# A change to a kernel

A Trainium2 kernel in raw Bass for eight cores. Each change is traced through the code before it is run; then its result is given, and at the end why.

## The inputs

From the reference program:

~~~python
D_MODEL = 1024
BATCH = 8
SEQ = 2048
DEPTH = 1
DEC_BATCH = 128
DEC_SEQ = 8
PAST_LEN = 16384
D_MIX = D_MODEL
POOL_WIDTH = D_MIX // 4
POOL_WINDOWS = (2, 4, 8, 16)
POOL_GROUP = POOL_WIDTH // len(POOL_WINDOWS)
POOL_HIST = max(POOL_WINDOWS) - 1
HGRN_WIDTH = D_MIX // 2
HGRN_EXPAND = 128
HGRN_HEADS = HGRN_WIDTH // HGRN_EXPAND
HGRN_DK = HGRN_EXPAND
HGRN_DV = HGRN_WIDTH // HGRN_HEADS
HGRN_FDIM = HGRN_HEADS * HGRN_DK
HGRN_CHUNK = 64
XATTN_WIDTH = D_MIX - POOL_WIDTH - HGRN_WIDTH
XATTN_HEADS = 4
XATTN_DH = XATTN_WIDTH // XATTN_HEADS
N_MEM = 256
D_FF = 2816
CONV_W = 3
EPS = 1e-6
SPLITS = (POOL_WIDTH,
          POOL_WIDTH + HGRN_FDIM,
          POOL_WIDTH + 2 * HGRN_FDIM,
          POOL_WIDTH + 2 * HGRN_FDIM + HGRN_WIDTH,
          POOL_WIDTH + 2 * HGRN_FDIM + 2 * HGRN_WIDTH)
D_IN = POOL_WIDTH + 2 * HGRN_FDIM + 2 * HGRN_WIDTH + XATTN_WIDTH
def setup_inputs(seed: int = 0) -> dict:
    key = jax.random.key(seed)
    ks = jax.random.split(key, 32)
    nrm = lambda k, shape, s: jax.random.normal(k, shape, jnp.float32) * s
    return {
        "x_prompt": nrm(ks[0], (BATCH, SEQ, D_MODEL), 1.0),
        "x_sample": nrm(ks[1], (DEC_BATCH, DEC_SEQ, D_MODEL), 1.0),
        "mem_prompt": nrm(ks[2], (BATCH, N_MEM, D_MODEL), 1.0),
        "state_pool": nrm(ks[3], (DEPTH, DEC_BATCH, POOL_HIST, POOL_WIDTH), 1.0),
        "state_hgrn": nrm(ks[4], (DEPTH, DEC_BATCH, HGRN_HEADS, HGRN_DK, HGRN_DV), 0.5),
        "state_conv": nrm(ks[5], (DEPTH, DEC_BATCH, CONV_W - 1, D_FF), 1.0),
        "cache_mem_k": nrm(ks[6], (DEPTH, DEC_BATCH, N_MEM, XATTN_HEADS, XATTN_DH), 1.0),
        "cache_mem_v": nrm(ks[7], (DEPTH, DEC_BATCH, N_MEM, XATTN_HEADS, XATTN_DH), 1.0),
        "ln1_g": 1.0 + nrm(ks[8], (DEPTH, D_MODEL), 0.02),
        "w_in": nrm(ks[9], (DEPTH, D_MODEL, D_IN), D_MODEL ** -0.5),
        "pool_w": nrm(ks[10], (DEPTH, len(POOL_WINDOWS), POOL_GROUP, POOL_GROUP), POOL_GROUP ** -0.5),
        "pool_scale": 1.0 + nrm(ks[11], (DEPTH, POOL_WIDTH), 0.02),
        "hgrn_lb_logits": nrm(ks[12], (DEPTH + 1, HGRN_FDIM), 0.1),
        "hgrn_onorm_g": 1.0 + nrm(ks[13], (DEPTH, HGRN_WIDTH), 0.02),
        "mem_norm_g": 1.0 + nrm(ks[14], (DEPTH, D_MODEL), 0.02),
        "w_mem_kv": nrm(ks[15], (DEPTH, D_MODEL, 2 * XATTN_WIDTH), D_MODEL ** -0.5),
        "w_out": nrm(ks[16], (DEPTH, D_MIX, D_MODEL), D_MIX ** -0.5),
        "ln2_g": 1.0 + nrm(ks[17], (DEPTH, D_MODEL), 0.02),
        "w_up": nrm(ks[18], (DEPTH, D_MODEL, 2 * D_FF), D_MODEL ** -0.5),
        "conv_w": nrm(ks[19], (DEPTH, CONV_W, D_FF), CONV_W ** -0.5),
        "conv_b": nrm(ks[20], (DEPTH, D_FF), 0.02),
        "w_down": nrm(ks[21], (DEPTH, D_FF, D_MODEL), D_FF ** -0.5),
        "lnf_g": 1.0 + nrm(ks[22], (D_MODEL,), 0.02),
    }
~~~

## The kernel

This version passes the check below. Parts that the changes do not touch are left out, as marked.

~~~python
import numpy as np
from contextlib import ExitStack
import concourse.bass as bass
import concourse.mybir as mybir
from concourse.bass_utils import run_bass_kernel_spmd
F32, BF16 = mybir.dt.float32, mybir.dt.bfloat16
AF = mybir.ActivationFunctionType
ALU = mybir.AluOpType
EPS = 1e-6
def make_consts():
    c = np.zeros((128, 576), np.float32)
    c[:, 0:128] = np.eye(128, dtype=np.float32)
# ... lines 13 to 29 left out
    def tick(self, *event):
        self.n += self.step
        assert event not in self.at, (self.name, event)
        self.at[event] = self.n
        return self.sem
# ... lines 35 to 39 left out
    def wait_ge(self, point):
        signal, value = point
        if self.passed.get(signal.name, 0) < value:
            self.passed[signal.name] = value
            self.e.wait_ge(signal.sem, value)
# ... lines 45 to 47 left out
    def of(self, *event):
        return self.tiles[self.counted.get(event, 0)]
class Rotation:
    def __init__(self, banks, ids):
        self.banks, self.ids, self.n = banks, ids, 0
    def take(self, pe, event, freed_by):
        b = self.ids[self.n % len(self.ids)]
        self.n += 1
        if b in self.banks.freed:
            pe.wait_ge(self.banks.freed[b])
        self.banks.freed[b] = freed_by
        self.banks.at[event] = b
        return self.banks.tiles[b]
# ... lines 61 to 75 left out
def program(nc, counted, counts):
# ... lines 77 to 93 left out
    with ExitStack() as es:
# ... lines 95 to 98 left out
        banks = Banks([es.enter_context(nc.psum_tensor("ps%d" % i, [128, 512], F32)) for i in range(8)], counted.get("banks", {}))
        all_banks = Rotation(banks, list(range(8)))
        ffn_banks = Rotation(banks, [0, 1, 2, 3])
        score_bank, key_bank, state_bank, long_bank = (Rotation(banks, [i]) for i in (4, 5, 6, 7))
        mix_banks = Rotation(banks, [0, 1, 2, 3, 4, 5])
# ... lines 104 to 135 left out
        qAT = U("qAT", [128, 4, 512], BF16); kAT = U("kAT", [128, 4, 512], BF16); kAk = U("kAk", [128, 4, 512], BF16); vtk = U("vtk", [128, 4, 512], BF16)
# ... lines 137 to 152 left out
        s_kAT = Q("s_kAT", [128, 4, 128], BF16); s_qAT = Q("s_qAT", [128, 4, 128], BF16); s_kAk = Q("s_kAk", [128, 512], BF16); s_vtk = Q("s_vtk", [128, 512], BF16)
# ... lines 154 to 204 left out
        in_mm, in_set, v_mm, vtk_set = sig('in_mm'), sig('in_set'), sig('v_mm'), sig('vtk_set')
        pool_dve, pool_mm, pool_set, u_tail = sig('pool_dve'), sig('pool_mm'), sig('pool_set'), sig('u_tail')
        pp_T, pp_set, d_opp = sig('pp_T'), sig('pp_set'), sig('d_opp', 16)
        k1_set, lnf_set, scan_set, ex_set, decay_set = sig('k1_set'), sig('lnf_set'), sig('scan_set'), sig('ex_set'), sig('decay_set')
        kA_T, kAk_set, sc_mm, pt_set, o_mm = sig('kA_T'), sig('kAk_set'), sig('sc_mm'), sig('pt_set'), sig('o_mm')
        z_mm, sf_set, sb_set, d_ohp = sig('z_mm'), sig('sf_set'), sig('sb_set'), sig('d_ohp', 16)
# ... lines 211 to 233 left out
        ahead = [[('n1', t + 1, s) for s in range(4)] for t in range(3)] + [[('n1', 4, 0)] + [('n2', 0, s) for s in range(3)]]
# ... lines 235 to 251 left out
        def pe_norm(of, t, s, rotation):
            pb = rotation.take(pe, ('hb', of, t, s), hT_set(of, t, s))[:].bitcast(BF16)
            hb = hbs[norm_no[(of, t, s)] % 2]
            pe.wait_ge(hb_set(of, t, s))
            for kk in range(8):
                ins = pe.e.transpose(out=pb[:, kk * 128:(kk + 1) * 128], in_=hb[:, kk * 128:(kk + 1) * 128], identity=idb[:])
            ins.then_inc(hb_T.tick(of, t, s), 1)
        def pe_in(t, j):
            p = all_banks.take(pe, ('in', t, j), in_set(t, j))
            for kk in range(8):
                ins = pe.e.matmul(p[:, :], lhsT=win[:, kk, j * 128:(j + 1) * 128], rhs=hT[:, kk, :], start=(kk == 0), stop=(kk == 7))
            ins.then_inc(in_mm.tick(t, j), 1)
        def pe_in_tile(t):
            pe.wait_ge(hT_set('n1', t, 3))
# ... lines 266 to 271 stand in the diff
            pe.wait_ge(d_win[1](0))
            for j in (6, 7, 8, 9):
                pe_in(t, j)
            pe.wait_ge(d_win[2](0))
            for s in range(4):
                p = all_banks.take(pe, ('v', t, s), vtk_set(t, s))
                for kk in range(8):
                    ins = pe.e.matmul(p[:, :], lhsT=hT[:, kk, s * 128:(s + 1) * 128], rhs=win[:, kk, 1280:1792], start=(kk == 0), stop=(kk == 7))
                ins.then_inc(v_mm.tick(t, s), 1)
# ... lines 281 to 287 left out
        def pe_start():
            for s in range(2):
                pe_norm('mem', 0, s, all_banks)
            pe.wait_ge(d_sc(0))
            for g in range(2):
                p = all_banks.take(pe, ('ah', g), ah_set(g))
                for j in range(16 * g, min(22, 16 * g + 16)):
                    ins = pe.e.transpose(out=p[:, (j % 16) * 32:(j % 16 + 1) * 32], in_=cst_tok[0:32, j * 128:(j + 1) * 128], identity=cst[0:32, 0:32])
                ins.then_inc(ah_T.tick(g), 1)
        def pe_in_sample():
            pe.wait_ge(hT_set('n1', 4, 0))
            for group, j0, n in (('u', 0, 2), ('q', 2, 4), ('f', 6, 4), ('g', 14, 4), ('qx', 18, 2)):
                p = all_banks.take(pe, ('in', 4, group), in_set(4, group))
                for j in range(j0, j0 + n):
# ... lines 302 to 307 stand in the diff
            ins.then_inc(v_mm.tick(4, 0), 1)
        def pe_memory():
            pe.wait_ge(d_wkv(0)); pe.wait_ge(hT_set('mem', 0, 1))
            w = wkv[:]
            for s in range(2):
                p = all_banks.take(pe, ('kv', s), v_set(s))
                for kk in range(8):
                    ins = pe.e.matmul(p[:, :], lhsT=hTm[:, kk, s * 128:(s + 1) * 128], rhs=w[:, kk, :], start=(kk == 0), stop=(kk == 7))
                ins.then_inc(kv_mm.tick(s), 1)
            for j in range(2):
                p = all_banks.take(pe, ('kt', j), kt_set(j))
# ... lines 319 to 321 left out
        def pe_pool(t, c):
            p = mix_banks.take(pe, ('pool', t, c), pool_set(t, c))
            pe.wait_ge(d_wbd(3)); pe.wait_ge(pool_dve(t, c, 'd'))
            pe.e.matmul(p[:, :], lhsT=wbd[:, c, :], rhs=dT[:, c, :], start=True, stop=True).then_inc(pool_mm.tick(t, c), 1)
        def pe_attn_scores(t, pr):
            pe.wait_ge(kt_set(1)); pe.wait_ge(in_set(t, 18 + pr))
            for hh in range(2):
                rows = slice(hh * 64, hh * 64 + 64)
                for mc in range(2):
                    p = mix_banks.take(pe, ('as', t, pr, hh, mc), pta_set(t, pr, hh, mc))
                    pe.e.matmul(p[:, :], lhsT=KT[rows, pr, mc * 128:(mc + 1) * 128], rhs=qxT[rows, pr, :], start=True, stop=True).then_inc(as_mm.tick(t, pr, hh, mc), 1)
        def pe_attn_out(t, pr):
            pO = mix_banks.take(pe, ('ao', t, pr), mixa_set(t, pr))
            pD = mix_banks.take(pe, ('ad', t, pr), ar_set(t, pr, 0))
            pe.wait_ge(v_set(1)); pe.wait_ge(pta_set(t, pr, 1, 1))
            for hh in range(2):
                h = pr * 2 + hh
                rows = slice(hh * 64, hh * 64 + 64)
                for mc in range(2):
                    pe.e.matmul(pO[rows, :], lhsT=Vb[:, mc, h * 64:(h + 1) * 64], rhs=PTa[:, hh, mc, :], start=(mc == 0), stop=(mc == 1))
                for mc in range(2):
                    ins = pe.e.matmul(pD[rows, :], lhsT=onesb[:, 0:64], rhs=PTa[:, hh, mc, :], start=(mc == 0), stop=(mc == 1))
            ins.then_inc(ao_mm.tick(t, pr), 1)
        def pe_katr(t, c2):
            pb = mix_banks.take(pe, ('kA', t, c2), kAk_set(t, c2))[:].bitcast(BF16)
            pe.wait_ge(decay_set(t, 3))
            for cc in (2 * c2, 2 * c2 + 1):
                for h in range(4):
                    o = (cc % 2) * 512 + h * 128
                    ins = pe.e.transpose(out=pb[:, o:o + 128], in_=kAT[:, h, cc * 128:(cc + 1) * 128], identity=idb[:])
            ins.then_inc(kA_T.tick(t, c2), 1)
        def pe_chunk_scores(t, cc):
            cs = slice(cc * 128, (cc + 1) * 128)
            pS = mix_banks.take(pe, ('sc', t, cc), pt_set(t, cc))
            pe.wait_ge(decay_set(t, 3))
            for h in range(4):
                ins = pe.e.matmul(pS[:, h * 128:(h + 1) * 128], lhsT=kAT[:, h, cs], rhs=qAT[:, h, cs], start=True, stop=True)
            ins.then_inc(sc_mm.tick(t, cc), 1)
        def pe_chunk_state(t, cc):
            pZ = mix_banks.take(pe, ('z', t, cc), sf_set(t, cc, 0))
            pe.wait_ge(kAk_set(t, cc // 2)); pe.wait_ge(vtk_set(t, cc))
            for h in range(4):
                hs = slice(h * 128, (h + 1) * 128)
                ins = pe.e.matmul(pZ[:, hs], lhsT=kAk[:, cc, hs], rhs=vtk[:, cc, hs], start=True, stop=True)
            ins.then_inc(z_mm.tick(t, cc), 1)
        def pe_chunk_out(t, cc):
            n = 4 * t + cc
            cs = slice(cc * 128, (cc + 1) * 128)
            pO = o_banks.take(pe, ('o', t, cc), t1_set(t, cc))
            pe.wait_ge(pt_set(t, cc)); pe.wait_ge(sb_set(n - 1) if n else consts_set('state'))
            for h in range(4):
                hs = slice(h * 128, (h + 1) * 128)
                pe.e.matmul(pO[:, hs], lhsT=vtk[:, cc, hs], rhs=PT[cc % 2][:, h, :], start=True, stop=False)
                ins = pe.e.matmul(pO[:, hs], lhsT=Sb[(n + 1) % 2][:, h, :], rhs=qAT[:, h, cs], start=False, stop=True)
            ins.then_inc(o_mm.tick(t, cc), 1)
        def pe_onorm(t, cc):
            p = mix_banks.take(pe, ('on', t, cc), onr_set(t, cc, 0))
            pe.wait_ge(osq_set(t, cc))
            pe.e.matmul(p[:, :], lhsT=onesb[:], rhs=osq[cc % 2][:], start=True, stop=True).then_inc(on_mm.tick(t, cc), 1)
        def pe_out(t, s, c):
            if t < 0:
                return
            p = mix_banks.take(pe, ('out', t, s, c), xo_set(t, s, c))
            pe.wait_ge(d_wout(0)); pe.wait_ge(pool_set(t, 1)); pe.wait_ge(mixh_set(t, s)); pe.wait_ge(mixa_set(t, 1))
            for kk in range(8):
# ... lines 387 to 428 stand in the diff
            for hh in range(2):
                for c in range(2):
                    o = (hh * 2 + c) * 120
                    ins = pe.e.transpose(out=p[:, o:o + 120], in_=sp_tok[0:120, hh, c * 128:(c + 1) * 128], identity=cst[0:120, 0:120])
            ins.then_inc(sp_T.tick(0), 1)
        def pe_sample_keys(g):
            pb = key_bank.take(pe, ('ks', g), kts_set(g))[:].bitcast(BF16)
# ... lines 436 to 442 left out
        def pe_sample_scores(g):
            g8 = g // 4
            if g % 4 == 0:
                score_bank.take(pe, ('ss', g8), pts_set(g8, 1))
            p = banks.tiles[banks.at[('ss', g8)]]
            pe.wait_ge(kts_set(g)); pe.wait_ge(in_set(4, 'qx'))
# ... lines 449 to 458 left out
        def pe_sample_attn(g):
            if g == 0:
                key_bank.take(pe, ('ao', 4, 0), mixa_set(4, 1))
# ... lines 462 to 478 left out
        def pe_sample_pool():
            p = score_bank.take(pe, ('pool', 4), pool_set(4, 1))
# ... lines 481 to 483 left out
        def pe_sample_pool_rows():
            pe.wait_ge(xpc_set(0))
            p = score_bank.take(pe, ('po',), spo_set(1))
# ... lines 487 to 491 left out
        def pe_sample_chunk():
            pb = score_bank.take(pe, ('kA', 4, 0), kAk_set(4, 0))[:].bitcast(BF16)
# ... lines 494 to 497 left out
            pS = state_bank.take(pe, ('sc', 4, 0), pt_set(4, 0))
# ... lines 499 to 501 left out
        def pe_sample_state(i):
            h, b4 = i // 4, (i % 4) * 4
            hs = slice(h * 128, (h + 1) * 128)
            if i == 0:
                long_bank.take(pe, ('o', 4, 0), t1_set(4, 0))
                pe.wait_ge(vtk_set(4, 0)); pe.wait_ge(pt_set(4, 0))
            pO = banks.tiles[banks.at[('o', 4, 0)]]
            if i % 4 == 0:
                pe.e.matmul(pO[:, hs], lhsT=s_vtk[:, hs], rhs=s_PT[:, h, :], start=True, stop=False)
            pZ = state_bank.take(pe, ('zs', i), s0_set(i))
# ... lines 512 to 518 left out
        def pe_sample_onorm():
            p = end_banks.take(pe, ('on', 4, 0), onr_set(4, 0, 0))
            pe.wait_ge(osq_set(4, 0))
            pe.e.matmul(p[:, :], lhsT=onesb[:], rhs=s_osq[:], start=True, stop=True).then_inc(on_mm.tick(4, 0), 1)
        def pe_sample_out():
            pe.wait_ge(pool_set(4, 1)); pe.wait_ge(mixh_set(4, 0)); pe.wait_ge(mixa_set(4, 1))
            for c in range(2):
                p = end_banks.take(pe, ('out', 4, 0, c), xo_set(4, 0, c))
# ... lines 527 to 550 left out
        def pe_up(t):
            take = up_banks.take if t else ffn_banks.take
            pe.wait_ge(hT_set('n2', t, 3))
            for j in range(22):
                r, o = j // 2, (j % 2) * 128
                pe.wait_ge(d_up[r](0))
                pa = take(pe, ('a', t, j), tap_set(t, j, 0))
# ... lines 558 to 560 left out
                pb = take(pe, ('b', t, j), m_set(t, j))
# ... lines 562 to 566 left out
        def pe_up_sample(g):
            pe.wait_ge(hT_set('n2', 4, 0))
            for side, o2, freed_by, done in (('a', 0, tap_set(4, g), a_mm), ('b', 256, m_set(4, g), b_mm)):
                p = side_banks.take(pe, (side, 4, g), freed_by)
# ... lines 571 to 575 left out
        def pe_conv_rows(t):
            pe.wait_ge(carry_set(4, 5) if t == 4 else carry_set(t, 21))
            for g in range(6):
                n4 = 4 if g < 5 else 2
                p = side_banks.take(pe, ('co', t, g), co_set(t, g))
# ... lines 581 to 585 left out
        def pe_down(t, s, c):
            p = up_banks.take(pe, ('dn', t, s, c), xd_set(t, s, c))
# ... lines 588 to 593 left out
        def pe_program():
            p = all_banks.take(pe, ('prm',), prm_set(0))
            pe.wait_ge(d_cst('prm')); pe.wait_ge(consts_set(0))
            pe.e.transpose(out=p[:, 0:126], in_=prm_st[0:126, 0:128], identity=cst[0:126, 0:126]).then_inc(prm_T.tick(0), 1)
            for s in range(4):
                pe_norm('n1', 0, s, all_banks)
            pe_in_tile(0)
            pe_memory()
            pe_mixers(0)
            for t in (1, 2, 3):
                pe_in_tile(t)
                pe_mixers(t)
            for c in range(2):
                p = all_banks.take(pe, ('pp', c), pp_set(c))
# ... lines 608 to 618 stand in the diff
                    pe_norm('n2', t + 1, 0, side_banks)
                    pe_norm('n2', t + 1, 1, side_banks)
                for s in range(4):
                    pe_down(t, s, 0)
                    if (t, s) == (0, 0):
                        pe_norm('n2', 4, 0, side_banks)
                    pe_down(t, s, 1)
                    if t == 0:
                        pe_norm('n2', 1, s, side_banks)
                    elif s < 2:
                        pe_norm('n2', t + 1, s + 2, side_banks)
# ... lines 630 to 639 left out
        def act_sq(of, t, s):
            n = norm_no[(of, t, s)]
            x, ready = norm_rows(of, t, s)
            act.wait_ge(ready)
            if (of, t, s) == ('n2', 4, 0):
                act.wait_ge(xo_set(4, 0, 0))
            if n >= 2:
                act.wait_ge(hb_T(*norms[n - 2]))
            act.e.activation(out=hbs[n % 2][:], in_=x[:], func=AF.Square, scale=1.0 / 32, accum_out=stat[:, n % 8:n % 8 + 1]).then_inc(sq_sum.tick(of, t, s), 1)
# ... lines 649 to 655 left out
        def act_scale(of, t, s):
            n = norm_no[(of, t, s)]
            act.wait_ge(rs_set(*lead[(of, t, s)]))
            act.e.activation(out=hbs[n % 2][:], in_=norm_rows(of, t, s)[0][:], func=AF.Copy, scale=stat[:, 8 + n % 8:9 + n % 8]).then_inc(hb_set.tick(of, t, s), 1)
        def act_in(t, j):
            act.wait_ge(in_mm(t, j))
            p = banks.of('in', t, j)[:, :]
            if j < 2:
                if t:
                    act.wait_ge(u_tail(t - 1))
                ins = act.e.activation(out=u[:, j, 15:527], in_=p, func=AF.Copy)
            elif j < 6:
                if t:
                    act.wait_ge(decay_set(t - 1, 3))
                ins = act.e.activation(out=QS[:, j - 2, :], in_=p, func=AF.Silu)
            elif j < 10:
                if t:
                    act.wait_ge(k1_set(t - 1, 3)); act.wait_ge(lnf_set(t - 1, 3))
                ins = act.e.activation(out=TH[:, j - 6, :], in_=p, func=AF.Tanh, scale=0.5)
            elif j < 18:
                if t:
                    act.wait_ge(mixh_set(t - 1, 3))
                ins = act.e.activation(out=GS[:, j - 14, :], in_=p, func=AF.Silu)
            else:
                if t:
# ... lines 681 to 691 stand in the diff
            act.wait_ge(in_set(t, 6 + h)); act.wait_ge(lb_step(3))
            act.e.activation(out=E2[h % 2][:], in_=TH[:, h, :], func=AF.Ln, scale=lbc[:, 4 + h:5 + h], bias=lbc[:, h:h + 1]).then_inc(lnf_set.tick(t, h), 1)
        def act_exp(t, h):
            act.wait_ge(scan_set(t, h))
            act.e.activation(out=E2[h % 2][:], in_=A[h % 2][:], func=AF.Exp, scale=-1.0).then_inc(ex_set.tick(t, h, 0), 1)
            act.wait_ge(ex_set(t, h, 0))
            act.e.activation(out=A[h % 2][:], in_=A[h % 2][:], func=AF.Exp).then_inc(ex_set.tick(t, h, 1), 1)
        def act_memory():
            for s in range(2):
                act.wait_ge(kv_mm(s))
                act.e.activation(out=kvt[:, s, :], in_=banks.of('kv', s)[:, :], func=AF.Copy).then_inc(kv_f32.tick(s), 1)
            for j in range(2):
                act.wait_ge(kt_mm(j))
                act.e.activation(out=KT[:, j, :], in_=banks.of('kt', j)[:, 0:256], func=AF.Copy).then_inc(kt_set.tick(j), 1)
        def act_attn_exp(t, pr):
            for hh in range(2):
                for mc in range(2):
                    if pr or t:
                        act.wait_ge(ao_mm(t, 0) if pr else ao_mm(t - 1, 1))
                    act.wait_ge(as_mm(t, pr, hh, mc))
                    act.e.activation(out=PTa[:, hh, mc, :], in_=banks.of('as', t, pr, hh, mc)[:, :], func=AF.Exp, scale=0.125).then_inc(pta_set.tick(t, pr, hh, mc), 1)
        def act_attn_recip(t, pr):
            act.wait_ge(ao_mm(t, pr))
            if pr or t:
                act.wait_ge(mixa_set(t, 0) if pr else mixa_set(t - 1, 1))
            act.e.activation(out=Ra[:, :], in_=banks.of('ad', t, pr)[:, :], func=AF.Ln).then_inc(ar_set.tick(t, pr, 0), 1)
            act.wait_ge(ar_set(t, pr, 0))
            act.e.activation(out=Ra[:, :], in_=Ra[:, :], func=AF.Exp, scale=-1.0).then_inc(ar_set.tick(t, pr, 1), 1)
        def act_katr(t, c2):
            act.wait_ge(kA_T(t, c2))
            if t:
                act.wait_ge(z_mm(t - 1, 3))
            act.e.activation(out=kAk[:, 2 * c2:2 * c2 + 2, :], in_=banks.of('kA', t, c2)[:].bitcast(BF16).rearrange("p (c n) -> p c n", c=2), func=AF.Copy).then_inc(kAk_set.tick(t, c2), 1)
        def act_state(t, cc):
            n = 4 * t + cc
            act.wait_ge(sf_set(t, cc, 1))
            if n:
                act.wait_ge(o_mm((n - 1) // 4, (n - 1) % 4))
            act.e.activation(out=Sb[n % 2][:], in_=Sf[:], func=AF.Copy).then_inc(sb_set.tick(n), 1)
        def act_osq(t, cc):
            act.wait_ge(o_mm(t, cc))
            if cc >= 2 or t:
                act.wait_ge(on_mm(t, cc - 2) if cc >= 2 else on_mm(t - 1, cc + 2))
            act.e.activation(out=osq[cc % 2][:], in_=banks.of('o', t, cc)[:, :], func=AF.Square).then_inc(osq_set.tick(t, cc), 1)
        def act_onorm(t, cc):
            r = s_R[:].rearrange("p h n -> p (h n)") if t == 4 else R[cc % 2][:]
            act.wait_ge(on_mm(t, cc))
            if t < 4 and (cc >= 2 or t):
                act.wait_ge(t1_set(t, cc - 2) if cc >= 2 else t1_set(t - 1, cc + 2))
            act.e.activation(out=r, in_=banks.of('on', t, cc)[:, :], func=AF.Ln, scale=1.0 / 128, bias=epsc).then_inc(onr_set.tick(t, cc, 0), 1)
            act.wait_ge(onr_set(t, cc, 0))
# ... lines 743 to 749 stand in the diff
                act_sq(*nx[1])
            for j in (6, 7, 8, 9):
                act_in(t, j)
            if t == 0:
                for s in range(2):
                    act_sq('mem', 0, s)
            act_ln(t, 0)
            act_ln(t, 1)
            if t == 0:
                act_rs('mem', 0, 0, 2)
                for s in range(2):
                    act_scale('mem', 0, s)
# ... lines 762 to 778 stand in the diff
                act_sq(*nx[0])
                act_sq(*nx[1])
            act_in(t, 18)
            act_in(t, 19)
# ... lines 783 to 818 stand in the diff
            act.wait_ge(in_mm(4, 'f'))
            act.e.activation(out=s_TH[:], in_=head('f'), func=AF.Tanh, scale=0.5).then_inc(in_set.tick(4, 'f'), 1)
            act.wait_ge(in_mm(4, 'g'))
# ... lines 822 to 829 stand in the diff
        def act_decay_sample():
            act.wait_ge(scan_set(4, 3))
            act.e.activation(out=s_E2[:], in_=s_A[:], func=AF.Exp, scale=-1.0).then_inc(ex_set.tick(4, 3, 0), 1)
            act.wait_ge(ex_set(4, 3, 0))
            act.e.activation(out=s_A[:], in_=s_A[:], func=AF.Exp).then_inc(ex_set.tick(4, 3, 1), 1)
        def act_sample_keys(g):
            act.wait_ge(ks_T(g))
# ... lines 837 to 840 left out
            act.e.activation(out=KTs[g % 2][:], in_=banks.of('ks', g)[:].bitcast(BF16).rearrange("p (b c m) -> p b c m", b=2, c=2), func=AF.Copy).then_inc(kts_set.tick(g), 1)
# ... lines 842 to 846 left out
        def act_sample(j):
            if j == 1:
                act.wait_ge(kA_T(4, 0))
                act.e.activation(out=s_kAk[:], in_=banks.of('kA', 4, 0)[:].bitcast(BF16)[:, 0:512], func=AF.Copy).then_inc(kAk_set.tick(4, 0), 1)
# ... lines 851 to 862 left out
            if j == 18:
                act.wait_ge(decay_set(4, 3))
                act_onorm(4, 0)
# ... lines 866 to 868 left out
        def act_up(t):
            act.wait_ge(y_sq(t - 1, 3) if t else out_mm(3, 3, 1))
            for j in range(22):
# ... lines 872 to 881 left out
                if t in (1, 2):
                    if j in (8, 10):
                        act_sq('n2', t + 1, (j - 8) // 2)
                    if j == 12:
                        act_rs('n2', t + 1, 0, 2)
                        act_scale('n2', t + 1, 0)
                    if j == 14:
                        act_scale('n2', t + 1, 1)
# ... lines 890 to 912 left out
        def act_program():
            act_sq('n1', 0, 0)
            act_sq('n1', 0, 1)
            act_rs('n1', 0, 0, 2)
            act_scale('n1', 0, 0)
            act_scale('n1', 0, 1)
            act_sq('n1', 0, 2)
            act_sq('n1', 0, 3)
            act_rs('n1', 0, 2, 2)
            act_scale('n1', 0, 2)
            act_scale('n1', 0, 3)
            act.wait_ge(lb_step(0))
# ... lines 925 to 934 stand in the diff
                if t == 0:
                    act_sq('n2', 4, 0)
                    act_rs('n2', 4, 0, 1)
                    act_scale('n2', 4, 0)
                for s in (0, 2):
                    if s or t == 0:
                        act_sq('n2', t + 1, s)
                        act_sq('n2', t + 1, s + 1)
                        act_rs('n2', t + 1, s, 2)
                        act_scale('n2', t + 1, s)
                        act_scale('n2', t + 1, s + 1)
# ... lines 946 to 955 left out
        def dve_norm(of, t, s):
            pb = banks.of('hb', of, t, s)[:].bitcast(BF16)
            gcol = 102 if of == 'n1' else 110 if of == 'n2' else 118
            out = hTm[:, :, s * 128:(s + 1) * 128] if of == 'mem' else hTs[:] if t == 4 else hT[:, :, s * 128:(s + 1) * 128]
            dve.wait_ge(prm_set(0)); dve.wait_ge(hb_T(of, t, s))
            if of == 'n1' and 0 < t < 4:
                dve.wait_ge(in_mm(t - 1, 19))
            elif of == 'n2':
                dve.wait_ge(in_mm(3, 19) if t == 0 else v_mm(4, 0) if t == 4 else b_mm(t - 1, 21))
            dve.e.tensor_tensor(out=out, in0=pb.rearrange("p (k n) -> p k n", k=8),
                                in1=prm[:, gcol:gcol + 8].unsqueeze(2).to_broadcast([128, 8, 128]), op=ALU.mult).then_inc(hT_set.tick(of, t, s), 1)
        def dve_pool(t, c):
# ... lines 968 to 982 left out
            dve.wait_ge(in_set(4, 'u') if sample else in_set(t, c))
# ... lines 984 to 1021 left out
        def dve_k1(t, h):
            dve.wait_ge(in_set(t, 6 + h)); dve.wait_ge(lb_step(3))
# ... lines 1024 to 1027 left out
            dve.wait_ge(lnf_set(t, h)); dve.wait_ge(consts_set(2))
            if h >= 2 or t:
                dve.wait_ge(decay_set(t, h - 2) if h >= 2 else decay_set(t - 1, h + 2))
            dve.e.tensor_tensor_scan(out=A[h % 2][:], data0=cm512[:, :], data1=E2[h % 2][:], initial=0.0, op0=ALU.mult, op1=ALU.add).then_inc(scan_set.tick(t, h), 1)
        def dve_decay(t, h):
            dve.wait_ge(ex_set(t, h, 1)); dve.wait_ge(in_set(t, 2 + h)); dve.wait_ge(k1_set(t, h))
            if t:
                dve.wait_ge(o_mm(t - 1, 3)); dve.wait_ge(sc_mm(t - 1, 3)); dve.wait_ge(sf_set(t - 1, 3, 1))
# ... lines 1036 to 1041 stand in the diff
                dve.wait_ge(o_mm(t, cc - 2) if cc >= 2 else o_mm(t - 1, cc + 2))
            dve.e.tensor_tensor(out=PT[cc % 2][:], in0=banks.of('sc', t, cc)[:, :].rearrange("p (h t) -> p h t", h=4),
                                in1=cmask.unsqueeze(1).to_broadcast([128, 4, 128]), op=ALU.mult).then_inc(pt_set.tick(t, cc), 1)
        def dve_state(t, cc):
            n = 4 * t + cc
            dve.wait_ge(z_mm(t, cc))
            dve.wait_ge(sb_set(n - 1) if n else consts_set('state'))
            dve.e.tensor_tensor(out=Sf[:], in0=Sf[:], in1=banks.of('z', t, cc)[:, :].rearrange("p (h v) -> p h v", h=4), op=ALU.add).then_inc(sf_set.tick(t, cc, 0), 1)
            dve.wait_ge(sf_set(t, cc, 0)); dve.wait_ge(decay_set(t, 3))
            dve.e.tensor_tensor(out=Sf[:], in0=Sf[:], in1=eAe[:, :, cc:cc + 1].to_broadcast([128, 4, 128]), op=ALU.mult).then_inc(sf_set.tick(t, cc, 1), 1)
        def dve_attn(t, pr):
            dve.wait_ge(ar_set(t, pr, 1))
            if t:
                dve.wait_ge(out_mm(t - 2, 3, 1) if t > 1 else kt_mm(1))
            dve.e.tensor_tensor(out=mixT[t % 2][:, 6 + pr, :], in0=banks.of('ao', t, pr)[:, :], in1=Ra[:, :], op=ALU.mult).then_inc(mixa_set.tick(t, pr), 1)
        def dve_onorm(t, cc):
            if t == 4:
                r, z, g, out = s_R[:].rearrange("p h n -> p (h n)"), s_t1[:].rearrange("p h n -> p (h n)"), s_GS, s_mixT
                dve.wait_ge(in_set(4, 'g'))
            else:
                r, z, g, out = R[cc % 2][:], t1[cc % 2][:], GS, mixT[t % 2]
                dve.wait_ge(in_set(t, 17))
# ... lines 1064 to 1072 left out
            cs = slice(cc * 128, (cc + 1) * 128)
            for h in range(4):
                ins = dve.e.scalar_tensor_tensor(out=out[:, 2 + h, cs], in0=z[:, h * 128:(h + 1) * 128], scalar=onorm(h), in1=g[:, h, cs], op0=ALU.mult, op1=ALU.mult)
            ins.then_inc(mixh_set.tick(t, cc), 1)
        def dve_out(t, s, c):
            if t < 0:
                return
            x = xr_of(t, s)[:, c * 512:(c + 1) * 512]
# ... lines 1081 to 1086 stand in the diff
                dve.wait_ge(pool_dve(t, 1, 'd'))
# ... lines 1088 to 1102 stand in the diff
                    dve_norm('mem', 0, s)
                for g in range(2):
                    n = 16 if g == 0 else 6
                    dve.wait_ge(ah_T(g))
                    dve.e.tensor_copy(out=ahist[:, 16 * g:16 * g + n, :, :], in_=banks.of('ah', g)[:, 0:n * 32].rearrange("p (j b r) -> p j b r", j=n, b=16)).then_inc(ah_set.tick(g), 1)
# ... lines 1108 to 1141 stand in the diff
                dve.e.tensor_scalar(out=s_K1[:, h, :], in0=s_TH[:, h, :], scalar1=lbc[:, 12 + h:13 + h], scalar2=lbc[:, 4 + h:5 + h], op0=ALU.mult, op1=ALU.add).then_inc(k1_set.tick(4, h), 1)
            for h in range(4):
                dve.wait_ge(lnf_set(4, h))
                dve.e.tensor_tensor_scan(out=s_A[:, h, :], data0=rmask, data1=s_E2[:, h, :], initial=0.0, op0=ALU.mult, op1=ALU.add).then_inc(scan_set.tick(4, h), 1)
        def dve_decay_sample():
            dve.wait_ge(ex_set(4, 3, 1)); dve.wait_ge(in_set(4, 'q')); dve.wait_ge(k1_set(4, 3))
            dve.e.tensor_tensor(out=s_qAT[:], in0=s_QS[:], in1=s_A[:], op=ALU.mult)
            dve.wait_ge(scan_set(4, 3))
# ... lines 1150 to 1155 left out
        def dve_vblk(i):
# ... lines 1157 to 1159 left out
            dve.wait_ge(vtk_set(4, 0))
            dve.e.tensor_tensor(out=vblk[i % 2][:], in0=s_vtk[:, h * 128:(h + 1) * 128].unsqueeze(1).to_broadcast([128, 4, 128]),
# ... lines 1162 to 1167 left out
        def dve_sample(j):
# ... lines 1169 to 1197 left out
            if j == 18:
                dve_onorm(4, 0)
            if j == 20:
                for c in range(2):
                    dve_out(4, 0, c)
# ... lines 1203 to 1286 left out
        def dve_program():
# ... lines 1288 to 1295 left out
            for s in range(4):
                dve_norm('n1', 0, s)
# ... lines 1298 to 1303 left out
            dve.e.memset(u[:, :, 0:15], 0.0)
            dve.e.memset(cm512[:], 1.0).then_inc(consts_set.tick(1), 1)
            dve.wait_ge(consts_set(1))
            dve.e.memset(cm512[:].rearrange("p (c t) -> p c t", t=128)[:, :, 0:1], 0.0).then_inc(consts_set.tick(2), 1)
            for t in range(4):
                dve_tile(t)
            dve.wait_ge(pool_dve(3, 1, 'd'))
# ... lines 1311 to 1323 stand in the diff
                if t:
                    dve_norm('n2', t + 1, 0)
                    dve_norm('n2', t + 1, 1)
                dve_bounds(t + 1)
                for s in range(4):
                    dve_down(t, s, 0)
                    if (t, s) == (0, 0):
                        dve_norm('n2', 4, 0)
                    dve_down(t, s, 1)
                    if t == 0:
                        dve_norm('n2', 1, s)
                    elif s < 2:
                        dve_norm('n2', t + 1, s + 2)
# ... lines 1337 to 1487 left out
        def sp_program():
# ... lines 1489 to 1498 left out
            for t in range(4):
                sp_xn(*ahead[t][0])
                sp_xn(*ahead[t][1])
# ... lines 1502 to 1507 left out
                sp_xn(*ahead[t][2])
                sp_xn(*ahead[t][3])
# ... lines 1510 to 1517 left out
            sp.wait_ge(pp_set(1))
# ... lines 1519 to 1522 left out
            sp.wait_ge(v_mm(4, 0))
# ... lines 1524 to 1530 left out
            sp.wait_ge(mixh_set(3, 3)); sp.wait_ge(o_mm(3, 3)); sp.wait_ge(z_mm(3, 3))
            for r in range(5, 8):
                sp_up(r)
            sp.wait_ge(o_mm(3, 3)); sp.wait_ge(scan_set(3, 3))
# ... lines 1535 to 1640 left out
~~~

## The check

Each version is built for the chip and then run in the instruction-level simulator with its race detector on. The run must end, and the outputs must be finite and agree with the reference within bounds. A version can fail by a data race, a semaphore race, a deadlock, NaN or inf, wrong values, a read of memory that it has not written, or a refusal by the build. The simulator fills memory that was never written with NaN and refuses most reads of bytes that still belong to an earlier tile.

## Change 1, to the kernel above

~~~diff
--- before.py
+++ after.py
@@ -266,6 +266,8 @@
             pe.wait_ge(d_wu(0))
             for j in (0, 1):
                 pe_in(t, j)
+            if t:
+                pe_onorm(t - 1, 3)
             pe.wait_ge(d_win[0](0))
             for j in (2, 3, 4, 5):
                 pe_in(t, j)
@@ -302,6 +304,8 @@
                     for kk in range(8):
                         ins = pe.e.matmul(p[:, (j - j0) * 128:(j - j0 + 1) * 128], lhsT=win[:, kk, j * 128:(j + 1) * 128], rhs=hTs[:, kk, :], start=(kk == 0), stop=(kk == 7))
                 ins.then_inc(in_mm.tick(4, group), 1)
+                if group == 'u':
+                    pe_onorm(3, 3)
             p = all_banks.take(pe, ('v', 4, 0), vtk_set(4, 0))
             for kk in range(8):
                 ins = pe.e.matmul(p[:, :], lhsT=hTs[:, kk, :], rhs=win[:, kk, 1280:1792], start=(kk == 0), stop=(kk == 7))
@@ -387,42 +391,41 @@
                 ins = pe.e.matmul(p[:, :], lhsT=mixT[t % 2][:, kk, s * 128:(s + 1) * 128], rhs=wout[:, kk, c * 512:(c + 1) * 512], start=(kk == 0), stop=(kk == 7))
             ins.then_inc(out_mm.tick(t, s, c), 1)
         def pe_mixers(t):
+            pe_norm(*ahead[t][0], mix_banks)
+            pe_norm(*ahead[t][1], mix_banks)
+            pe_katr(t, 0)
+            pe_chunk_scores(t, 0)
+            pe_chunk_scores(t, 1)
+            pe_out(t - 1, 0, 0)
+            pe_katr(t, 1)
+            pe_chunk_state(t, 0)
+            pe_out(t - 1, 0, 1)
+            pe_chunk_out(t, 0)
+            pe_chunk_state(t, 1)
             pe_pool(t, 0)
             pe_pool(t, 1)
             pe_attn_scores(t, 0)
-            pe_out(t - 1, 0, 0)
-            pe_katr(t, 0)
-            pe_chunk_scores(t, 0)
-            pe_chunk_scores(t, 1)
-            pe_out(t - 1, 0, 1)
-            pe_katr(t, 1)
-            pe_chunk_state(t, 0)
+            pe_out(t - 1, 1, 0)
+            pe_chunk_scores(t, 2)
+            pe_chunk_out(t, 1)
+            pe_chunk_state(t, 2)
+            pe_onorm(t, 0)
             pe_attn_out(t, 0)
-            pe_out(t - 1, 1, 0)
-            pe_chunk_state(t, 1)
             pe_attn_scores(t, 1)
             pe_out(t - 1, 1, 1)
-            pe_chunk_out(t, 0)
-            pe_chunk_scores(t, 2)
-            pe_norm(*ahead[t][0], mix_banks)
+            pe_chunk_scores(t, 3)
+            pe_chunk_out(t, 2)
+            pe_chunk_state(t, 3)
+            pe_onorm(t, 1)
             pe_out(t - 1, 2, 0)
-            pe_onorm(t, 0)
-            pe_chunk_out(t, 1)
-            pe_chunk_state(t, 2)
-            pe_norm(*ahead[t][1], mix_banks)
+            pe_attn_out(t, 1)
+            pe_norm(*ahead[t][2], mix_banks)
             pe_out(t - 1, 2, 1)
-            pe_attn_out(t, 1)
-            pe_onorm(t, 1)
-            pe_chunk_out(t, 2)
-            pe_chunk_scores(t, 3)
-            pe_chunk_state(t, 3)
+            pe_chunk_out(t, 3)
+            pe_onorm(t, 2)
             pe_out(t - 1, 3, 0)
-            pe_onorm(t, 2)
-            pe_norm(*ahead[t][2], mix_banks)
+            pe_norm(*ahead[t][3], mix_banks)
             pe_out(t - 1, 3, 1)
-            pe_chunk_out(t, 3)
-            pe_norm(*ahead[t][3], mix_banks)
-            pe_onorm(t, 3)
         def pe_sample_hist():
             pe.wait_ge(d_sp(0))
             p = long_bank.take(pe, ('sp', 0), xp_set(1))
@@ -608,11 +611,10 @@
                 pe.wait_ge(in_set(3, c))
                 pe.e.transpose(out=p[0:15, 0:128], in_=u[:, c, 512:527], identity=ident).then_inc(pp_T.tick(c), 1)
             pe_in_sample()
+            pe_norm('n2', 0, 3, all_banks)
             for s in range(4):
                 for c in range(2):
                     pe_out(3, s, c)
-                if s == 0:
-                    pe_norm('n2', 0, 3, all_banks)
             for t in range(3):
                 pe_up(t)
                 if t:
@@ -681,11 +683,6 @@
                     act.wait_ge(as_mm(t - 1, 1, 1, 1))
                 ins = act.e.activation(out=qxT[:, j - 18, :], in_=p, func=AF.Copy)
             ins.then_inc(in_set.tick(t, j), 1)
-        def act_v(t, s):
-            act.wait_ge(v_mm(t, s))
-            if t:
-                act.wait_ge(o_mm(t - 1, 3)); act.wait_ge(z_mm(t - 1, 3))
-            act.e.activation(out=vtk[:, s, :], in_=banks.of('v', t, s)[:, :], func=AF.Copy).then_inc(vtk_set.tick(t, s), 1)
         def act_ln(t, h):
             if h >= 2 or t:
                 act.wait_ge(decay_set(t, h - 2) if h >= 2 else decay_set(t - 1, h + 2))
@@ -743,7 +740,11 @@
             act.e.activation(out=r, in_=r, func=AF.Exp, scale=-0.5).then_inc(onr_set.tick(t, cc, 1), 1)
         def act_tile(t):
             nx = ahead[t]
-            for j in (0, 1, 2, 3, 4, 5):
+            for j in (0, 1):
+                act_in(t, j)
+            if t:
+                act_onorm(t - 1, 3)
+            for j in (2, 3, 4, 5):
                 act_in(t, j)
             if t:
                 act_sq(*nx[0])
@@ -762,17 +763,14 @@
             else:
                 act_rs(*nx[0], 2)
             act_exp(t, 0)
-            act_v(t, 0)
             act_ln(t, 2)
             act_exp(t, 1)
-            act_v(t, 1)
             act_ln(t, 3)
             act_exp(t, 2)
-            act_v(t, 2)
             act_exp(t, 3)
-            act_v(t, 3)
             if t:
                 act_scale(*nx[0])
+                act_scale(*nx[1])
             for j in (14, 15, 16, 17):
                 act_in(t, j)
             if t == 0:
@@ -783,36 +781,36 @@
             if t == 0:
                 act_rs(*nx[0], 2)
                 act_scale(*nx[0])
-            act_scale(*nx[1])
+                act_scale(*nx[1])
             if t == 0:
                 act_memory()
-            act_attn_exp(t, 0)
             act_katr(t, 0)
             act_katr(t, 1)
-            act_attn_recip(t, 0)
             act_state(t, 0)
-            act_attn_exp(t, 1)
             act_osq(t, 0)
+            act_attn_exp(t, 0)
+            act_sq(*nx[2])
             act_state(t, 1)
-            act_sq(*nx[2])
+            act_osq(t, 1)
             act_onorm(t, 0)
-            act_osq(t, 1)
-            act_state(t, 2)
             act_sq(*nx[3])
             act_rs(*nx[2], 2)
-            act_attn_recip(t, 1)
-            act_onorm(t, 1)
+            act_attn_recip(t, 0)
+            act_attn_exp(t, 1)
+            act_state(t, 2)
             act_osq(t, 2)
             act_scale(*nx[2])
+            act_onorm(t, 1)
+            act_attn_recip(t, 1)
             act_scale(*nx[3])
+            act_osq(t, 3)
             act_state(t, 3)
             act_onorm(t, 2)
-            act_osq(t, 3)
-            act_onorm(t, 3)
         def act_in_sample():
             act.wait_ge(decay_set(3, 3)); act.wait_ge(k1_set(3, 3)); act.wait_ge(ex_set(3, 3, 1))
             act.wait_ge(in_mm(4, 'u')); act.wait_ge(pool_dve(3, 1, 'd')); act.wait_ge(pp_T(1))
             act.e.activation(out=xp[:, :, :, 15:23], in_=banks.of('in', 4, 'u')[:, 0:256].rearrange("p (c b t) -> p c b t", c=2, b=16), func=AF.Copy).then_inc(in_set.tick(4, 'u'), 1)
+            act_onorm(3, 3)
             head = lambda g: banks.of('in', 4, g)[:, :].rearrange("p (h t) -> p h t", h=4)
             act.wait_ge(in_mm(4, 'q'))
             act.e.activation(out=s_QS[:], in_=head('q'), func=AF.Silu).then_inc(in_set.tick(4, 'q'), 1)
@@ -822,8 +820,6 @@
             act.e.activation(out=s_GS[:], in_=head('g'), func=AF.Silu).then_inc(in_set.tick(4, 'g'), 1)
             act.wait_ge(in_mm(4, 'qx'))
             act.e.activation(out=s_qxT[:], in_=banks.of('in', 4, 'qx')[:, 0:256].rearrange("p (c t) -> p c t", c=2), func=AF.Copy).then_inc(in_set.tick(4, 'qx'), 1)
-            act.wait_ge(v_mm(4, 0))
-            act.e.activation(out=s_vtk[:], in_=banks.of('v', 4, 0)[:, :], func=AF.Copy).then_inc(vtk_set.tick(4, 0), 1)
             act.wait_ge(in_set(4, 'f'))
             for h in range(4):
                 act.e.activation(out=s_E2[:, h, :], in_=s_TH[:, h, :], func=AF.Ln, scale=lbc[:, 4 + h:5 + h], bias=lbc[:, h:h + 1]).then_inc(lnf_set.tick(4, h), 1)
@@ -925,10 +921,10 @@
             act.e.activation(out=lbc[:, 8:12], in_=lbc[:, 8:12], func=AF.Tanh, scale=0.5).then_inc(lb_tanh.tick(0), 1)
             for t in range(4):
                 act_tile(t)
-            act_in_sample()
             act_sq('n2', 0, 3)
             act_rs('n2', 0, 3, 1)
             act_scale('n2', 0, 3)
+            act_in_sample()
             act_decay_sample()
             for t in range(3):
                 act_up(t)
@@ -1036,6 +1032,11 @@
             dve.e.tensor_tensor(out=qAT[:, h, :], in0=QS[:, h, :], in1=A[h % 2][:], op=ALU.mult)
             dve.e.tensor_tensor(out=kAT[:, h, :], in0=K1[h % 2][:], in1=E2[h % 2][:], op=ALU.mult)
             dve.e.tensor_copy(out=eAe[:, h, :], in_=A[h % 2][:].rearrange("p (c t) -> p c t", t=128)[:, :, 127]).then_inc(decay_set.tick(t, h), 1)
+        def dve_v(t, s):
+            dve.wait_ge(v_mm(t, s))
+            if t:
+                dve.wait_ge(o_mm(t - 1, 3)); dve.wait_ge(z_mm(t - 1, 3))
+            dve.e.tensor_copy(out=vtk[:, s, :], in_=banks.of('v', t, s)[:, :]).then_inc(vtk_set.tick(t, s), 1)
         def dve_mask(t, cc):
             dve.wait_ge(sc_mm(t, cc))
             if cc >= 2 or t:
@@ -1081,6 +1082,8 @@
             dve.wait_ge(out_mm(t, s, c)); dve.wait_ge(d_xr_of(t, s)(t, s))
             dve.e.tensor_tensor(out=x, in0=banks.of('out', t, s, c)[:, :], in1=x, op=ALU.add).then_inc(xo_set.tick(t, s, c), 1)
         def dve_tile(t):
+            if t:
+                dve_onorm(t - 1, 3)
             dve_pool(t, 0)
             dve_pool(t, 1)
             if t < 3:
@@ -1088,15 +1091,19 @@
                 dve.e.tensor_copy(out=u[:, :, 0:15], in_=u[:, :, 512:527]).then_inc(u_tail.tick(t), 1)
             dve_k1(t, 0)
             dve_k1(t, 1)
+            dve_v(t, 0)
             dve_scan(t, 0)
             dve_scan(t, 1)
+            dve_v(t, 1)
             dve_decay(t, 0)
             dve_k1(t, 2)
             dve_scan(t, 2)
             dve_decay(t, 1)
+            dve_v(t, 2)
             dve_k1(t, 3)
             dve_scan(t, 3)
             dve_decay(t, 2)
+            dve_v(t, 3)
             dve_decay(t, 3)
             if t == 0:
                 for s in range(2):
@@ -1108,34 +1115,33 @@
                 for s in range(2):
                     dve.wait_ge(kv_f32(s))
                     dve.e.tensor_copy(out=Vb[:, s, :], in_=banks.of('kv', s)[:, 256:512]).then_inc(v_set.tick(s), 1)
+            dve_norm(*ahead[t][0])
+            dve_norm(*ahead[t][1])
+            dve_mask(t, 0)
+            dve_mask(t, 1)
+            dve_out(t - 1, 0, 0)
+            dve_state(t, 0)
+            dve_out(t - 1, 0, 1)
+            dve_state(t, 1)
             dve_pool_out(t, 0)
             dve_pool_out(t, 1)
-            dve_out(t - 1, 0, 0)
-            dve_mask(t, 0)
-            dve_mask(t, 1)
-            dve_out(t - 1, 0, 1)
-            dve_state(t, 0)
             dve_out(t - 1, 1, 0)
+            dve_mask(t, 2)
+            dve_state(t, 2)
+            dve_onorm(t, 0)
             dve_attn(t, 0)
-            dve_state(t, 1)
             dve_out(t - 1, 1, 1)
-            dve_norm(*ahead[t][0])
-            dve_mask(t, 2)
-            dve_out(t - 1, 2, 0)
-            dve_onorm(t, 0)
-            dve_state(t, 2)
-            dve_norm(*ahead[t][1])
-            dve_out(t - 1, 2, 1)
-            dve_attn(t, 1)
-            dve_onorm(t, 1)
             dve_mask(t, 3)
             dve_state(t, 3)
+            dve_onorm(t, 1)
+            dve_out(t - 1, 2, 0)
+            dve_attn(t, 1)
+            dve_norm(*ahead[t][2])
+            dve_out(t - 1, 2, 1)
+            dve_onorm(t, 2)
             dve_out(t - 1, 3, 0)
-            dve_norm(*ahead[t][2])
-            dve_onorm(t, 2)
+            dve_norm(*ahead[t][3])
             dve_out(t - 1, 3, 1)
-            dve_norm(*ahead[t][3])
-            dve_onorm(t, 3)
         def dve_gate_sample():
             for h in range(4):
                 dve.wait_ge(in_set(4, 'f')); dve.wait_ge(decay_set(3, 3))
@@ -1311,13 +1317,15 @@
             for c in range(2):
                 dve.wait_ge(pp_T(c))
                 dve.e.tensor_copy(out=ppo[0:15, c * 128:(c + 1) * 128], in_=banks.of('pp', c)[0:15, 0:128]).then_inc(pp_set.tick(c), 1)
+            dve_onorm(3, 3)
             dve.wait_ge(v_mm(4, 0))
             dve_gate_sample()
+            dve.e.tensor_copy(out=s_vtk[:], in_=banks.of('v', 4, 0)[:, :]).then_inc(vtk_set.tick(4, 0), 1)
+            dve_norm('n2', 0, 3)
             for s in range(4):
                 dve_out(3, s, 0)
                 dve_out(3, s, 1)
                 if s == 0:
-                    dve_norm('n2', 0, 3)
                     dve_decay_sample()
             for t in range(3):
                 dve_up(t)
~~~

### Trace

1. The hunks in order.
- `pe_in_tile`: `pe_onorm(t - 1, 3)` is added after `in(t,0)` and `in(t,1)`; it takes a bank from `mix_banks`.
- `pe_in_sample`: `pe_onorm(3, 3)` is added after group `'u'`.
- `pe_mixers`: the order changes, and `pe_onorm(t, 3)` leaves the end.
- `pe_program`: `pe_norm('n2',0,3)` moves ahead of the tile-3 `pe_out` calls.
- `act_v` is removed; `dve_v` writes `vtk` and ticks `vtk_set` instead.
- `act_tile`: `act_onorm(t-1,3)` goes after `act_in` of 0 and 1, and the rest is reordered.
- `act_in_sample`: `act_onorm(3,3)` is added after `'u'`, and the copy into `s_vtk` goes away. `act_program` runs the `n2` norm first.
- `dve_tile` and `dve_program`: `dve_onorm(t-1,3)` comes first in a tile, `dve_onorm(3,3)` follows the `pp` copies, `s_vtk` is copied on DVE, and `dve_norm('n2',0,3)` moves earlier.

2. `dve_v`: who orders the `vtk` write? It keeps the three waits of `act_v`: `v_mm(t, s)`, `o_mm(t - 1, 3)` and `z_mm(t - 1, 3)`. It reads fp32 PSUM and writes bf16 SBUF. The Trainium skill's PSUM page allows VectorE to read PSUM, and only its PSUM writes need 4-byte dtypes. Readers on PE wait on `vtk_set`. This is closed.

3. The `s_vtk` copy follows `dve.wait_ge(v_mm(4, 0))`, printed three lines above it. Its readers `dve_vblk` and `pe_sample_state` wait on `vtk_set(4, 0)`. This is closed.

4. Bank rotation with the moved onorm. `Rotation.take` waits on `banks.freed[b]`, and `freed` is shared by all rotations. `pe_chunk_out` takes from `o_banks` with `freed_by = t1_set(t, cc)`. `t1_set(t,3)` comes from `dve_onorm(t,3)`, which multiplies by `r`, written by `act_onorm`, which waits on `on_mm(t,3)`, which PE produces in `pe_onorm(t,3)`. Question: does any take placed on PE before that `pe_onorm` get the bank of `o(t,3)`?

5. The takes of `all_banks` are numbered from 0.
- `prm` is 0, and the four `n1` norms are 1 to 4.
- A tile takes 16 `in` groups (0 to 9 and 14 to 19) and 4 `v`, so 20.
- Tile 0 also holds the four takes of `pe_start` (two `mem` norms, two `ah`). Its call is not in the printed body of `pe_program`, so it falls in left-out lines 281 to 287; DVE's `dve_tile(0)` drains the results between the gates and the memory step.
- Tile 0 is 5 to 28, and `pe_memory` (two `kv`, two `kt`) is 29 to 32.
- Tile 1 is 33 to 52, tile 2 is 53 to 72, tile 3 is 73 to 92.
- `pp` 0 and 1 are 93 and 94, and `in(4,'u')` is 95.

6. The banks of `o`. The definition of `o_banks` is in left-out lines. `mix_banks` is `[0, 1, 2, 3, 4, 5]`, and `o` tiles live across mix takes, so banks 6 and 7 are what remain. With ids in that order, `o(t,cc)` has index 4t+cc: `cc = 2` gets bank 6 and `cc = 3` gets bank 7. `o(3,3)` is index 15, bank 7.

7. Tile 1: `in(1,0)` is 33, bank 1, and `in(1,1)` is 34, bank 2. In tile 0 of the new order the mix takes are 31: norms in banks 0 and 1, `kA` 2, `sc` 3 and 4, `kA` 5, `z` 0 and 1, `pool` 2 and 3, `as` 4, 5, 0, 1, `sc` 2, `z` 3, `on` 4, `ao` 5, `ad` 0, `as` 1 to 4, `sc` 5, `z` 0, `on(0,1)` 1, `ao` 2, `ad` 3, norm 4, `on(0,2)` 5, norm 0. Bank 1 is freed by `onr_set(0,1,0)` and bank 2 by `mixa_set(0,1)`, both queued in tile 0. `on(0,3)` is mix index 31, bank 1, freed by `in_set(1,0)`, which ACT issues before `act_onorm(0,3)`. `in(1,6)` is index 39, bank 7, and waits for `t1_set(0,3)`, but `pe_onorm(0,3)` is then already issued. Tile 1 closes.

8. Tile 2: index 53 is bank 5 and 54 is bank 6. Bank 6 held `o(1,2)`, freed by `t1_set(1,2)` from `dve_onorm(1,2)` inside `dve_tile(1)`. The mix count is 32 + 39 = 71, so `on(1,3)` takes bank 5, freed by `in_set(2,0)`. Closed. Tile 3: indices 73 and 74 are banks 1 and 2, both mix banks whose frees are issued in tile 2. `o(2,3)` in bank 7 is met only at index 79, after the onorm. Closed.

9. The sample tile: `pp` at 93 is bank 5 and at 94 is bank 6, which waits for `t1_set(3,2)` from `dve_tile(3)`; that is reachable. `in(4,'u')` at 95 has 95 mod 8 = 7. Bank 7 was last taken by `o(3,3)`, since index 87 in tile 3 came before the mixers and mix takes never touch 7. The take therefore emits a PE wait on `t1_set(3, 3)`.

10. The chain is then followed.
- PE stops at the take of `in(4,'u')` for `t1_set(3,3)`.
- DVE runs the `pp` copies and enters `dve_onorm(3, 3)`, which needs `onr_set(3,3,1)`.
- ACT in `act_in_sample` first does `act.wait_ge(in_mm(4, 'u'))`, a matmul PE has not issued, and `act_onorm(3, 3)` stands behind it and waits for `on_mm(3, 3)`.
- `on_mm(3, 3)` is incremented by `pe_onorm(3, 3)`, which the diff places after `in_mm.tick(4, group)` for `'u'` on the same PE queue.

PE issues matmuls in program order, as the Trainium skill's TensorE page states, and a wait holds the queue. The cycle is closed on every schedule. In the earlier order `pe_onorm(3,3)` ended `pe_mixers(3)`, so `t1_set(3,3)` could arrive.

11. Remaining places. `PTa`, `osq` and `R` keep their waits; `act_onorm(t-1,3)` waits on `t1_set(t-1,1)`, which is issued before. `GS` of tile t waits on `mixh_set(t-1,3)`, now first in `dve_tile(t)`. `pe_out(3,s,c)` waits on `mixh_set(3,s)` and comes after the sample onorm. None of these adds a fault ahead of the cycle.

12. Forecast: the certain fault is the bank-7 wait at `in(4,'u')`. The residual doubt is the left-out `o_banks` list and the placement of `pe_start`, which could shift the parity. On the counts above the run stops with PE, ACT and DVE waiting on each other.

Verdict before the run: it deadlocks (chance of passing: 8 in 100).

### Result

The version deadlocked.

~~~text
DeadlockException: Deadlock detected!
simulate(): machine quiescent with 5 timeline(s) still parked — deadlock:
  Core 0: DVE waits for ACT, ACT waits for PE, PE waits for DVE.
  Core 0: DVE is stuck at I-7689 (EventSemaphore, just before kernel.py:1072): onr_set (Sem199) is 30 and must be >= 32. ACT I-6242 (Activation, kernel.py:738) would add 1, but comes 6 instructions after I-6236, where ACT is stuck; 3 more instructions would add to it.
  Core 0: ACT is stuck at I-6236 (EventSemaphore, just before kernel.py:812): in_mm (Sem172) is 64 and must be >= 65. PE I-1881 (Matmult, kernel.py:305) would add 1, but comes 16 instructions after I-1865, where PE is stuck; 4 more instructions would add to it.
  Core 0: PE is stuck at I-1865 (EventSemaphore, just before kernel.py:305): t1_set (Sem200) is 15 and must be >= 16. DVE I-7690 (TensorTensor, kernel.py:1072) would add 1, but comes 1 instruction after I-7689, where DVE is stuck; 1 more instruction would add to it.
  Core 0: PL is stuck at I-9083 (EventSemaphore, just before kernel.py:1380): mixh_set (Sem201) is 15 and must be >= 16. DVE I-7695 (TensorScalarPtr, kernel.py:1076) would add 1, but comes 6 instructions after I-7689, where DVE is stuck; 1 more instruction would add to it.
  Core 0: SP is stuck at I-9338 (EventSemaphore, just before kernel.py:1486): v_mm (Sem174) is 16 and must be >= 17. PE I-2005 (Matmult, kernel.py:311) would add 1, but comes 140 instructions after I-1865, where PE is stuck.
~~~

## Trying a fix

Steps 9 and 10 found this fault. PE's t1_set at 15, needing 16, is the take of bank 7 for `in(4,'u')`. ACT's in_mm at 64, needing 65, is that group's matmul, and DVE's onr_set at 30, needing 32, is `act_onorm(3, 3)` queued behind ACT's wait.

~~~diff
--- before.py
+++ after.py
@@ -299,4 +299,5 @@
         def pe_in_sample():
             pe.wait_ge(hT_set('n1', 4, 0))
+            pe_onorm(3, 3)
             for group, j0, n in (('u', 0, 2), ('q', 2, 4), ('f', 6, 4), ('g', 14, 4), ('qx', 18, 2)):
                 p = all_banks.take(pe, ('in', 4, group), in_set(4, group))
@@ -305,6 +306,4 @@
                         ins = pe.e.matmul(p[:, (j - j0) * 128:(j - j0 + 1) * 128], lhsT=win[:, kk, j * 128:(j + 1) * 128], rhs=hTs[:, kk, :], start=(kk == 0), stop=(kk == 7))
                 ins.then_inc(in_mm.tick(4, group), 1)
-                if group == 'u':
-                    pe_onorm(3, 3)
             p = all_banks.take(pe, ('v', 4, 0), vtk_set(4, 0))
             for kk in range(8):
@@ -809,7 +808,7 @@
         def act_in_sample():
             act.wait_ge(decay_set(3, 3)); act.wait_ge(k1_set(3, 3)); act.wait_ge(ex_set(3, 3, 1))
+            act_onorm(3, 3)
             act.wait_ge(in_mm(4, 'u')); act.wait_ge(pool_dve(3, 1, 'd')); act.wait_ge(pp_T(1))
             act.e.activation(out=xp[:, :, :, 15:23], in_=banks.of('in', 4, 'u')[:, 0:256].rearrange("p (c b t) -> p c b t", c=2, b=16), func=AF.Copy).then_inc(in_set.tick(4, 'u'), 1)
-            act_onorm(3, 3)
             head = lambda g: banks.of('in', 4, g)[:, :].rearrange("p (h t) -> p h t", h=4)
             act.wait_ge(in_mm(4, 'q'))
~~~

`on_mm(3,3)` and both `onr_set` ticks now precede every wait for group `'u'`, so DVE can tick `t1_set(3,3)` and free bank 7. Moving only one queue would leave the cycle. `on(3,3)` has mix index 151, bank 1, freed by `hT_set('n2',0,1)` inside `dve_tile(3)`. The main risk is a race hidden behind the stop, such as DVE's `s_vtk` copy or the early `n2` norm against left-out storage overlays; the printed waits show none. Chance of passing: 80 in 100.

The patched version passed the check.

The run confirms that moving `pe_onorm(3, 3)` and `act_onorm(3, 3)` ahead of group `'u'` ends the deadlock and that no second fault was hidden; the patched version was not run on a chip. It cures the fault. It gives up the deferral of both past `'u'`, while tiles 1 to 3 keep theirs. Neither move was tested alone. The printed lines show no second place to mend.

## Why change 1 failed

The kernel's own `Rotation.take` decides this case: PE waits on `banks.freed[b]`, whichever rotation used the bank last, and its later instructions stay behind that wait. So nothing that the freeing signal depends on may stand behind the take. Before the change the same take was safe, because `pe_onorm(t, 3)`, `act_onorm(t, 3)` and `dve_onorm(t, 3)` ended each tile. The waits are in the emitted instruction streams, so a chip would hang as well.

The trace in hindsight. The forecast was right. Steps 9 and 10 decided it, and the message shows their three-engine cycle.

Step 3, "printed three lines above it": the `v_mm(4, 0)` wait is two lines above the `s_vtk` copy. Step 10, ACT "first does `act.wait_ge(in_mm(4, 'u'))`": three waits, on `decay_set`, `k1_set` and `ex_set`, precede it there. Neither alters the cycle.

Steps 5 and 6 placed `pe_start` and chose banks 6 and 7 from left-out lines, and step 4 assumed the unseen `t1` wait. The stuck values settle that `'u'` waits for the sixteenth `t1_set`, which needs `onr_set`. The patched version bears out the dependence: with the two calls ahead of that group, the run ends.

To carry over. When a step is moved behind a later bank take on the same engine, or on another engine behind a wait for work that follows the take, count the rotation across all rotations sharing those banks, and check that the take's freeing signal does not depend on the moved step.
